# A change to a kernel

A Trainium2 kernel in raw Bass. Each change is traced through the code before it is run; then its result is given, and at the end why.

## The inputs

From the reference program:

~~~python
D_MODEL = 1024
BATCH = 1
SEQ = 256
DEPTH = 1
DEC_BATCH = 8
DEC_SEQ = 8
PAST_LEN = 2048
PAGE_SIZE = 128
MIX_WIDTH = D_MODEL
ATTN_WIDTH = MIX_WIDTH // 2
CONV_CH = MIX_WIDTH - ATTN_WIDTH
N_HEADS = 8
HEAD_DIM = ATTN_WIDTH // N_HEADS
MOBA_BLOCK = 256
MOBA_TOPK = 3
Q_CHUNK = 32
CONV_K = 31
GN_GROUPS = 8
D_FF = ((8 * D_MODEL // 3 + 255) // 256) * 256
DEEPNORM_ALPHA = (2.0 * DEPTH) ** 0.25
DEEPNORM_BETA = (8.0 * DEPTH) ** -0.25
LN_EPS = 1e-5
NEG_INF = -1e30
kernel_name = 'hymba_moba_conformer_macaron_decoder_step'
_drawn_inputs = setup_inputs
def setup_inputs(seed: int = 0) -> dict:
    key = jax.random.key(seed)
    ks = jax.random.split(key, 32)
    n_pages = PAST_LEN // PAGE_SIZE
    n_pool = (DEC_BATCH * n_pages * 5) // 4
    f32 = jnp.float32
    def nrm(k, shape, s):
        return jax.random.normal(k, shape, f32) * s
    w_in = nrm(ks[8], (DEPTH, D_MODEL, 3 * ATTN_WIDTH + 2 * CONV_CH), D_MODEL ** -0.5)
    w_in = w_in.at[:, :, 2 * ATTN_WIDTH:3 * ATTN_WIDTH].multiply(DEEPNORM_BETA)
    page_table = jax.random.permutation(ks[5], n_pool)[:DEC_BATCH * n_pages].reshape(DEC_BATCH, n_pages).astype(jnp.int32)
    return {
        'x_prompt': nrm(ks[0], (BATCH, SEQ, D_MODEL), 1.0),
        'x_sample': nrm(ks[1], (DEC_BATCH, DEC_SEQ, D_MODEL), 1.0),
        'cache_k': nrm(ks[2], (DEPTH, n_pool, N_HEADS, PAGE_SIZE, HEAD_DIM), 1.0),
        'cache_v': nrm(ks[3], (DEPTH, n_pool, N_HEADS, PAGE_SIZE, HEAD_DIM), 1.0),
        'state_conv': nrm(ks[4], (DEPTH, DEC_BATCH, CONV_K - 1, CONV_CH), 1.0),
        'page_table': page_table,
        'c_prompt': nrm(ks[6], (BATCH, D_MODEL), 1.0),
        'c_sample': nrm(ks[7], (DEC_BATCH, D_MODEL), 1.0),
        'w_ada': nrm(ks[9], (DEPTH, D_MODEL, 9 * D_MODEL), D_MODEL ** -0.5),
        'b_ada': nrm(ks[10], (DEPTH, 9 * D_MODEL), 0.02),
        'ffn1_wg': nrm(ks[11], (DEPTH, D_MODEL, D_FF), D_MODEL ** -0.5),
        'ffn1_wu': nrm(ks[12], (DEPTH, D_MODEL, D_FF), D_MODEL ** -0.5),
        'ffn1_wd': nrm(ks[13], (DEPTH, D_FF, D_MODEL), D_FF ** -0.5 * DEEPNORM_BETA),
        'w_in': w_in,
        'w_dw': nrm(ks[14], (DEPTH, CONV_K, CONV_CH), CONV_K ** -0.5),
        'b_dw': nrm(ks[15], (DEPTH, CONV_CH), 0.02),
        'gn_g': 1.0 + nrm(ks[16], (DEPTH, CONV_CH), 0.05),
        'gn_b': nrm(ks[17], (DEPTH, CONV_CH), 0.02),
        'beta_attn': 1.0 + nrm(ks[18], (DEPTH, ATTN_WIDTH), 0.05),
        'beta_conv': 1.0 + nrm(ks[19], (DEPTH, CONV_CH), 0.05),
        'w_out': nrm(ks[20], (DEPTH, MIX_WIDTH, D_MODEL), MIX_WIDTH ** -0.5 * DEEPNORM_BETA),
        'ffn2_wg': nrm(ks[21], (DEPTH, D_MODEL, D_FF), D_MODEL ** -0.5),
        'ffn2_wu': nrm(ks[22], (DEPTH, D_MODEL, D_FF), D_MODEL ** -0.5),
        'ffn2_wd': nrm(ks[23], (DEPTH, D_FF, D_MODEL), D_FF ** -0.5 * DEEPNORM_BETA),
        'ln_g': 1.0 + nrm(ks[24], (DEPTH, 3, D_MODEL), 0.05),
        'ln_b': nrm(ks[25], (DEPTH, 3, D_MODEL), 0.02),
    }
def setup_inputs(seed=0):
    import zlib
    import numpy as np
    out = dict(_drawn_inputs(seed))
    spreads = {}
    factors = {'b_dw': 8.0, 'gn_g': 7.606, 'gn_b': 22.089, 'beta_attn': 64.0, 'beta_conv': 8.0}
    for name, (base, spread) in spreads.items():
        noise = np.random.default_rng([zlib.crc32(name.encode()), seed]).standard_normal(out[name].shape)
        drawn = base * np.exp(spread * noise) if base else spread * noise
        out[name] = __import__('jax').numpy.asarray(drawn.astype(out[name].dtype))
    for name, factor in factors.items():
        out[name] = (out[name] * factor).astype(out[name].dtype)
    return out
~~~

## The kernel

This version passes the check below. Parts that the changes do not touch are left out, as marked.

~~~python
from contextlib import ExitStack
import numpy as np
import concourse.bass as bass
from concourse import mybir
F32 = mybir.dt.float32
F32R = mybir.dt.float32r
I32 = mybir.dt.int32
U32 = mybir.dt.uint32
ALU = mybir.AluOpType
ACT = mybir.ActivationFunctionType
AX = mybir.AxisListType.X
AXY = mybir.AxisListType.XY
P = 128
D = 1024
NCH = D // P
# ... lines 16 to 18 left out
T = SEQ + NS
# ... lines 20 to 33 left out
EPS = 1e-5
# ... lines 35 to 37 left out
UMAX = NCH * UC
# ... lines 39 to 41 left out
C_ID, C_SEL, C_LN, C_GN, C_REL = 0, P, P + 16, 2 * P + 16, 3 * P + 16
# ... lines 43 to 46 left out
C_M = C_RC + 8
C_EPS = C_M + 1
C_SUM = C_EPS + 1
C_SWAP = C_SUM + P
# ... lines 51 to 57 stand in the diff
    c[:, C_ID:C_ID + P] = np.eye(P)
    c[:, C_LN:C_LN + P] = 1.0 / D
    c[:, C_GN:C_GN + P] = (p[:, None] // 64 == p[None, :] // 64) / 64.0
    for at, q0, keys in ((0, 0, P), (P, P, 2 * P)):
# ... lines 62 to 70 left out
    key = np.arange(120) - 56
    ok = (key[None, :] >= 0) & (key[None, :] <= t[:, None]) & (r[:, None] == h[:, None] % 2)
    c[:, C_OWN:C_OWN + 120] = np.where(ok, m[:, None] * (key[None, :] - t[:, None]), NEG)
    c[:, C_IOTA:C_IOTA + 8] = np.arange(8)[None, :]
# ... lines 75 to 80 stand in the diff
        for r_ in range(2):
            at = C_TURN + QG * (2 * e + r_)
            c[:, at:at + QG] = ((h[:, None] == 2 * (col[None, :QG] // 8) + e) & (r[:, None] == r_) & (t[:, None] == col[None, :QG] % 8))
    c[:, C_GSUM:C_GSUM + 2] = (p[:, None] // 64 == np.arange(2)[None, :]) / 64.0
    c[:, C_GOUT:C_GOUT + P] = p[:, None] % QG == col[None, :] // 64
# ... lines 86 to 142 left out
def slot_before(phase, u):
    if phase[0] == WIN[0]:
        if u == 0:
            return -1
        return phase[0] + u - (2 if u == WIN[2] - 1 else 3)
    if phase[0] == WOUT[0]:
        return (WIN[0] + 9, WIN[0] + 8, WIN[0] + 6, WOUT[0])[u]
# ... lines 150 to 156 stand in the diff
        def sb(name, shape, dt=F32, stack=es):
            return stack.enter_context(nc.sbuf_tensor(name, shape, dt))
        def sem(name):
            return es.enter_context(nc.semaphore(name))
        bank = es.enter_context(nc.psum_tensor("bank", [P, 8, 512], F32))
        con = sb("con", [P, C_N])
        xT = sb("xT", [P, NCH, T])
        yT = sb("yT", [P, NCH, T])
        mh = sb("mh", [P, NCH, T], F32R)
        with ExitStack() as scope:
            s_even = sb("s_even", [P, NCH * T], F32, scope)
        ml = sb("ml", [P, NCH, T], F32R)
# ... lines 169 to 181 left out
        fold_g = sb("fold_g", [P, 2, NCH, 9])
        fold_b = sb("fold_b", [P, 2, NCH, 9])
        cT = sb("cT", [P, NCH, QG])
        pages = sb("pages", [1, DB * NPG], I32)
        tmp = sb("tmp", [P, 4, T])
# ... lines 187 to 194 left out
        with ExitStack() as scope:
            yrow = sb("yrow", [P, 3, D], F32, scope)
# ... lines 197 to 230 left out
        csam = tmp[:, :, :].rearrange("p a t -> p (a t)")[0:NS, 2 * T:2 * T + CC]
# ... lines 232 to 241 left out
        def kT_view(k, half):
            return kT[:, k % 2, 1024 * half:1024 * half + 1024].rearrange("p (x n q) -> p x q n", x=4, q=2)
        def bank_keys(half):
            return bank[:, 2 * half:2 * half + 2, :].rearrange("p b (x q n) -> p (b x) q n", x=2, q=2)
        ident = con[:, C_ID:C_ID + P]
        lnones = con[:, C_LN:C_LN + P]
        gnones = con[:, C_GN:C_GN + P]
        ld_c, c_t, ld_ident = sem("ld_c"), sem("c_t"), sem("ld_ident")
        ld_con, ld_par, ld_x, ld_pages, ld_state = sem("ld_con"), sem("ld_par"), sem("ld_x"), sem("ld_pages"), sem("ld_state")
        raw_in = [sem(f"raw_in{k}") for k in range(RING)]
        kv_in = [sem(f"kv_in{k}") for k in range(KV_RING)]
        w_hi, w_lo, w_used, ada_used = sem("w_hi"), sem("w_lo"), sem("w_used"), sem("ada_used")
        ada_in = [sem("ada_in0"), sem("ada_in1")]
        wo_in = [sem("wo_in0"), sem("wo_in1")]
        par_t, x_t, c_zero, c_silu, par_ready, x_in = (sem(n) for n in ("par_t", "x_t", "c_zero", "c_silu", "par_ready", "x_in"))
        ada_row, ada_t, ada_out = (sem(n) for n in ("ada_row", "ada_t", "ada_out"))
        m_ready, mh_ready, ml_ready, ax_ready, y_ready = (sem(n) for n in ("m_ready", "mh_ready", "ml_ready", "ax_ready", "y_ready"))
# ... lines 259 to 265 stand in the diff
        h_ready = [sem("h_ready1"), sem("h_ready2")]
        hh_ready = [sem("hh_ready1"), sem("hh_ready2")]
        hl_ready = [sem("hl_ready1"), sem("hl_ready2")]
        n_ready = sem("n_ready")
        dve_step, act_step, pool_step = sem("dve_step"), sem("act_step"), sem("pool_step")
        win_mm, sig_ready, glu_ready, u_out = (sem(n) for n in ("win_mm", "sig_ready", "glu_ready", "u_out"))
        tok_t, tok_out, st_t, st_in, gl_t, gl_out = (sem(n) for n in ("tok_t", "tok_out", "st_t", "st_in", "gl_t", "gl_out"))
        pad_ready, conv_ready = sem("pad_ready"), sem("conv_ready")
        ps_mm, ps_ready, pmax_ready, pexp, pp_ready, pp_t, pp_out, pv_mm, pv_out = (
            sem(n) for n in ("ps_mm", "ps_ready", "pmax_ready", "pexp", "pp_ready", "pp_t", "pp_out", "pv_mm", "pv_out"))
        q_zero, q_ready = sem("q_zero"), sem("q_ready")
        gs_copy, gsum_ready, gate_mm, nmax_ready, swap_mm, rsum_mm, ri_ready = (
            sem(n) for n in ("gs_copy", "gsum_ready", "gate_mm", "nmax_ready", "swap_mm", "rsum_mm", "ri_ready"))
        kt_ready, kt_low, kt_high, k_used, s_evac, own_ready, eb_ready, ex_ready, pt_ready, pt_evac, v_used, av_evac = (
            sem(n) for n in ("kt_ready", "kt_low", "kt_high", "k_used", "s_evac", "own_ready", "eb_ready", "ex_ready",
                             "pt_ready", "pt_evac", "v_used", "av_evac"))
        acc_ready, acc_evac, at_mm = sem("acc_ready"), sem("acc_evac"), sem("at_mm")
        conv_prompt, conv_sample = sem("conv_prompt"), sem("conv_sample")
        gm_mm, gc_ready, gq_ready, gv_mm, gs_ready, gx_ready, gy_ready = (
            sem(n) for n in ("gm_mm", "gc_ready", "gq_ready", "gv_mm", "gs_ready", "gx_ready", "gy_ready"))
        gr_ready, ge_mm = sem("gr_ready"), sem("ge_mm")
        ysum_step = sem("ysum_step")
        fold_step, fold_ready = sem("fold_step"), sem("fold_ready")
        out_t, out_row, stored = sem("out_t"), sem("out_row"), sem("stored")
        stored_early, stored_conv = sem("stored_early"), sem("stored_conv")
# ... lines 291 to 305 left out
        def page_numbers(b, engine=mybir.EngineType.SP):
            _, page = nc.values_load_multi_w_load_instructions(
# ... lines 308 to 310 left out
        def load_pages(eng, cache, kvi, page, xs=range(4)):
            slot = kv_raw(kvi)
            for x in xs:
                src = i["cache_" + cache][0][bass.ds(page[2 * x], 1)]
                if cache == "k":
                    eng.dma_start(slot[:, 512 * x:512 * x + 512], src.rearrange("a h (g r) d -> (a h g) (r d)", r=8)).then_inc(kv_in[kv_slot(kvi)], 16)
                else:
                    eng.dma_start(slot[x:P:4, :].rearrange("p (h f) -> p h f", h=NH),
                                  src.rearrange("a h (g r) d -> g (a h) (r d)", r=4)).then_inc(kv_in[kv_slot(kvi)], 16)
        @block.sync
        def _(sp):
            sp.dma_start(con[:, 0:C_LN], i["consts"][:, 0:C_LN]).then_inc(ld_ident, 16)
            def slot_of(phase, u):
                return (phase[1] + u) % RING
            def load(phase, u, src, size, wait):
# ... lines 326 to 328 left out
                sp.dma_start(raw[:, k, 0:size].rearrange("p (k c) -> p k c", c=UC), src).then_inc(raw_in[k], 16)
# ... lines 330 to 365 left out
            sp.dma_start(con[:, C_LN:C_N], i["consts"][:, C_LN:C_N]).then_inc(ld_con, 16)
# ... lines 367 to 414 left out
            for u in range(2, WOUT[2]):
                load(WOUT, u, cols(i["w_out"], slice(UC * u, UC * u + UC)), NCH * UC, (v_used, 24 + u - 1))
# ... lines 417 to 419 left out
            for n in range(6):
                half, tt = n // 3, n % 3
                w = P if tt < 2 else NS
                c = slice(512 * half, 512 * half + 512)
                sp.wait_ge(out_row, n + 1)
                dst = o["y_prompt"][0, P * tt:P * tt + P, c] if tt < 2 else o["y_sample"].rearrange("b t f -> (b t) f")[:, c]
                sp.dma_start(dst, yrow[0:w, tt, c]).then_inc(stored, 16)
# ... lines 427 to 430 left out
        def _(pool):
            def y_sums(n):
                for q in range(1, 4):
# ... lines 434 to 436 left out
                    pool.tensor_tensor(tmp[:, 3, :], yT[:, 0, :] if q == 1 else tmp[:, 3, :], yT[:, q, :], ALU.add).then_inc(ysum_step, 1)
            def late_sum(n, q):
# ... lines 439 to 443 left out
                pool.tensor_tensor(tmp[:, 3, :], yT[:, 4, :] if q == 5 else tmp[:, 3, :], yT[:, q, :], ALU.add).then_inc(ysum_step, 1)
            def square_sum(n, q):
                pool.wait_ge(sq_ready, 8 * n + q + 1)
                if q > 1:
                    pool.wait_ge(sqsum_step, 6 * n + q - 1)
                pool.tensor_tensor(tmp[:, 2, :], tmp[:, 0, :] if q == 1 else tmp[:, 2, :], tmp[:, q % 2, :], ALU.add).then_inc(sqsum_step, 1)
            def norm(n):
                y_sums(n)
                for q in range(1, 5):
                    square_sum(n, q)
                late_sum(n, 5)
# ... lines 455 to 464 stand in the diff
            pool.dma_start(prow[0:72, 0, :], i["b_ada"].rearrange("o (r f) -> (o r) f", f=P)).then_inc(ld_par, 16)
            pool.dma_start(prow[72:96, 0, :], i["ln_g"].rearrange("o j (r f) -> (o j r) f", f=P)).then_inc(ld_par, 16)
            pool.dma_start(prow[96:120, 0, :], i["ln_b"].rearrange("o j (r f) -> (o j r) f", f=P)).then_inc(ld_par, 16)
            for n, name in enumerate(("b_dw", "gn_g", "gn_b", "beta_attn", "beta_conv")):
# ... lines 469 to 474 left out
            for n in range(2):
                pool.tensor_tensor(fold_g[:, n], sc[:, n], par1[:, 72 + 8 * n:80 + 8 * n].unsqueeze(2).to_broadcast([P, 8, 9]), ALU.mult)
                ins = pool.tensor_tensor(fold_b[:, n], sc[:, n], par1[:, 96 + 8 * n:104 + 8 * n].unsqueeze(2).to_broadcast([P, 8, 9]), ALU.mult)
# ... lines 478 to 482 left out
            pool.tensor_scalar(par1[:, 72:88], par1[:, 72:88], ALPHA, None, ALU.mult)
            pool.tensor_scalar(par1[:, 96:112], par1[:, 96:112], ALPHA, None, ALU.mult).then_inc(fold_ready, 1)
# ... lines 485 to 492 left out
            for c in range(1, NCC):
                pool.wait_ge(glu_ready, c + 1)
                acc_c = yT[:, NCC + c, :]
                sam = cbuf[:, c, ST + SEQ:CB].rearrange("p (b k) -> p b k", b=DB)
                for k in range(TAPS):
                    w = dwT[:, NCC * k + c:NCC * k + c + 1]
                    to = acc_c if k == 0 else tmp[:, k % 2, :]
                    more = (par2[:, c:c + 1], ALU.mult, ALU.add) if k == 0 else (None, ALU.mult)
# ... lines 501 to 512 left out
        def _(act):
            def hi(phase, u, size=NCH * UC, more=0):
# ... lines 515 to 528 left out
                act.copy(wh(slot_w(phase, u))[:, 0:size], landed(phase, u)[:, 0:size]).then_inc(w_hi, 1)
# ... lines 530 to 536 left out
            def ada_rows(a, a_, b=4):
# ... lines 538 to 540 left out
                act.copy(rows[:, a_ % 2, :], bank[:, b + a_ % 2, 0:UC]).then_inc(ada_row, 1)
            def split_m(u):
                for n in mod_chunks(u):
                    act.wait_ge(m_ready, n + 1)
                    act.copy(mh[:, n, :], yT[:, n, :]).then_inc(mh_ready, 1)
            for u in range(ADA0):
                ada_rows(u, u)
                if u == X_AT:
                    for n in range(6):
                        act.wait_ge(x_t, n + 1)
                        tt, half = n // 2, n % 2
                        w = P if tt < 2 else NS
                        act.copy(xT[:, 4 * half:4 * half + 4, P * tt:P * tt + w],
# ... lines 554 to 558 left out
            def up(ffn, phase, down):
                gr, sr, hr, hhr = g_ready[ffn], silu_ready[ffn], h_ready[ffn], hh_ready[ffn]
                def body(pair, pair_):
# ... lines 562 to 567 left out
                    for cc in range(2):
# ... lines 569 to 574 left out
                        act.activation(tmp[:, cc, :], bank[:, cc, 0:T], ACT.Silu).then_inc(sr, 1)
# ... lines 576 to 579 left out
                    for cc in range(2):
                        act.wait_ge(hr, 2 * pair + cc + 1)
                        act.copy(hh[:, bass.ds(2 * pair + cc, 1), :].rearrange("p a t -> p (a t)"), tmp[:, 2 + cc, :]).then_inc(hhr, 1)
# ... lines 583 to 585 left out
            def square(n, q):
# ... lines 587 to 592 left out
                act.activation(tmp[:, q % 2, :], yT[:, q, :], ACT.Square).then_inc(sq_ready, 1)
# ... lines 594 to 605 left out
                        square(n, 4)
                        square(n, 5)
            def norm(n, first, meanwhile=lambda: None):
                act.wait_ge(ld_con, 16)
# ... lines 610 to 622 stand in the diff
                        act.wait_ge(m_ready, 8 * (1 + n) + q + 1)
                        act.copy(mh[:, q, :], uT[:, q, :]).then_inc(mh_ready, 1)
                    elif q % 2:
                        continue
                    act.wait_ge(xn_ready, 8 * n + q + 1)
                    act.activation(xT[:, q, :], yT[:, q, :], ACT.Identity, scale=par1[:, 72 + 8 * n + q:73 + 8 * n + q],
                                   bias=par1[:, 96 + 8 * n + q:97 + 8 * n + q]).then_inc(x_ready, 1)
# ... lines 630 to 632 left out
            def tokens_out(e):
# ... lines 634 to 636 left out
                act.copy(tok[:, :, f:f + 256], bank[:, 4, :].rearrange("p (g c) -> p g c", g=2)).then_inc(tok_out, 1)
                act.wait_ge(tok_t, 2 * e + 2)
                act.copy(sam[:, f:f + 256], bank[0:NS, 5, 0:256]).then_inc(tok_out, 1)
            def queries_spread():
                act.wait_ge(u_out, 12)
                act.wait_ge(q_zero, 2)
                for e in range(2):
                    act.copy(qo[64 * e:64 * e + 64, :, :, 24 * e:24 * e + DT].rearrange("p b m t -> p m b t"),
                             uT[64 * e:64 * e + 64, 0:NHP, SEQ:T].rearrange("p m (b t) -> p m b t", b=DB))
                for r in range(2):
                    for e in range(2):
                        at = 16 * e + 8 * r
                        ins = act.copy(qb[64 * r:64 * r + 64, :, :, :].rearrange("p b (m e) c -> p m e b c", e=2)[:, :, e, :, at:at + DT],
                                       uT[64 * e:64 * e + 64, 0:NHP, SEQ:T].rearrange("p m (b t) -> p m b t", b=DB))
                ins.then_inc(q_ready, 1)
            def glu_rows():
                act.wait_ge(gl_t, 1)
                act.copy(cout, bank[0:ST, 6, :]).then_inc(gl_out, 1)
                act.wait_ge(gl_t, 2)
                act.copy(csam, bank[0:NS, 7, :]).then_inc(gl_out, 1)
            def prompt_exp(h):
                act.wait_ge(pmax_ready, h + 1)
                for q, (a, b) in enumerate(((0, P), (P, 3 * P))):
                    ins = act.activation(ps_[:, h % 3, a:b], ps_[:, h % 3, a:b], ACT.Exp, bias=pm[:, h % 3, q:q + 1],
                                         accum_out=pz[:, h % 3, q:q + 1])
                ins.then_inc(pexp, 1)
            def prompt_turned(h):
# ... lines 664 to 666 left out
                act.copy(ppT[:, h % 2, :], bank[:, 7, 0:384]).then_inc(pp_out, 1)
            def prompt_out(m):
                act.wait_ge(pv_mm, 2 * m + 2)
                act.copy(yT[:, m, 0:SEQ], bank[:, 5, 256:512]).then_inc(pv_out, 1)
            for u, b in enumerate(WIN_ORDER):
                for cc in range(2):
# ... lines 673 to 675 left out
                    src = bank[:, 2 * (u % 2) + cc, 0:T]
                    if c >= 16:
                        act.activation(yT[:, c - 16, :], src, ACT.Sigmoid).then_inc(sig_ready, 1)
                    elif c < 4:
                        act.mul(uT[:, c, :], src, HD ** -0.5).then_inc(u_out, 1)
                    elif c < 12:
                        act.copy(uT[:, c, :], src).then_inc(u_out, 1)
# ... lines 683 to 715 left out
            def keys_low(j, between={}):
# ... lines 717 to 721 left out
                for k in range(8):
# ... lines 723 to 728 left out
                    act.copy(kT_view(k, 0), bank_keys(0)).then_inc(kt_low, 1)
# ... lines 730 to 747 left out
            def probs_turned(j):
                for r in range(4):
                    act.wait_ge(pt_ready, 5 * j + r + 1)
                    act.copy(pT[:, 512 * r:512 * r + 512], bank[:, 4 + r % 2, :]).then_inc(pt_evac, 1)
                act.wait_ge(pt_ready, 5 * j + 5)
                act.copy(po[:, :], bank[0:NS, 6, 0:2 * P]).then_inc(pt_evac, 1)
# ... lines 754 to 757 left out
            def group_squares():
                act.wait_ge(stored_conv, 16 * DB)
                for c in range(NCC):
                    act.wait_ge(gc_ready, c + 1)
                    act.activation(tmp[:, c, :], yT[:, NCC + c, :], ACT.Square).then_inc(gq_ready, 1)
# ... lines 763 to 777 left out
            act.activation(tmp[:, 0, :], bank[:, 0, 0:T], ACT.Sqrt, bias=con[:, C_EPS:C_EPS + 1]).then_inc(gs_ready, 1)
            hi(WOUT, 0)
            act.wait_ge(ge_mm, NCC)
            for c in range(NCC):
                act.wait_ge(gx_ready, c + 1)
                act.activation(tmp[:, c, :], yT[:, NCC + c, :], ACT.Silu, scale=par2[:, 4 + c:5 + c], bias=par2[:, 8 + c:9 + c]).then_inc(gy_ready, 1)
                act.wait_ge(gy_ready, c + 1)
                act.mul(mh[:, NCC + c, :], tmp[:, c, :], par2[:, 16 + c:17 + c]).then_inc(mh_ready, 1)
# ... lines 786 to 790 left out
            for c in range(NHP):
                act.mul(mh[:, c, :], yT[:, c, :], par2[:, 12 + c:13 + c]).then_inc(mh_ready, 1)
# ... lines 793 to 803 left out
        def _(dve):
            step = [0]
            def link(ins):
                ins.then_inc(dve_step, 1)
                step[0] = step[0] + 1
                dve.wait_ge(dve_step, step[0])
            def lo(phase, u, size=NCH * UC, more=0):
# ... lines 811 to 815 left out
                dve.tensor_tensor(wl(slot_w(phase, u))[:, 0:size], landed(phase, u)[:, 0:size], wh(slot_w(phase, u))[:, 0:size].bitcast(F32),
                                  ALU.subtract).then_inc(w_lo, 1)
# ... lines 818 to 827 left out
            def ada_turn(a, a_, b=6):
                dve.wait_ge(ada_t, a + 1)
                at = 2 * (ADA_ORDER[a] if isinstance(a, int) and a < len(ADA_ORDER) else a)
                dve.tensor_tensor(adaT[:, bass.ds(at, 2), :], bank[:, b + a_ % 2, 0:18].rearrange("p (c r) -> p c r", c=2),
                                  par1[:, bass.ds(at, 2)].unsqueeze(2).to_broadcast([P, 2, 9]), ALU.add).then_inc(ada_out, 1)
            def half_gate(sub):
                g = adaT[:, (3 * sub + 2) * NCH:(3 * sub + 3) * NCH, :]
                link(dve.tensor_scalar(g, g, 0.5, None, ALU.mult))
            def samples(ap):
                return ap[:, SEQ:T].rearrange("p (b t) -> p b t", b=DB)
            def vec(sub, kind, n):
                return adaT[:, (3 * sub + kind) * NCH + n, :]
            def per_seq(v):
                return v[:, 1:9].unsqueeze(2).to_broadcast([P, DB, DT])
            def modulate(sub, n):
                x, y = xT[:, n, :], yT[:, n, :]
                sc, sh = vec(sub, 1, n), vec(sub, 0, n)
                dve.tensor_scalar(y[:, 0:SEQ], x[:, 0:SEQ], sc[:, 0:1], sh[:, 0:1], ALU.mult, ALU.add)
                link(dve.tensor_tensor(samples(y), samples(x), per_seq(sc), ALU.mult))
                dve.tensor_tensor(samples(y), samples(y), per_seq(sh), ALU.add).then_inc(m_ready, 1)
            def low(n, count, src=yT):
                dve.wait_ge(mh_ready, count)
                dve.tensor_tensor(ml[:, n, :], src[:, n, :], mh[:, n, :].bitcast(F32), ALU.subtract).then_inc(ml_ready, 1)
            def add_residual(sub, n, src, ready):
                dve.wait_ge(*ready)
                g = vec(sub, 2, n)
                dve.scalar_tensor_tensor(yT[:, n, 0:SEQ], src[:, 0:SEQ], g[:, 0:1], xT[:, n, 0:SEQ], ALU.mult, ALU.add)
                link(dve.tensor_tensor(samples(yT[:, n, :]), samples(src), per_seq(g), ALU.mult))
                dve.tensor_tensor(samples(yT[:, n, :]), samples(yT[:, n, :]), samples(xT[:, n, :]), ALU.add).then_inc(y_ready, 1)
            def up(ffn, phase, down):
                sr, ur, hr, hhr, hlr = silu_ready[ffn], u_ready[ffn], h_ready[ffn], hh_ready[ffn], hl_ready[ffn]
                def body(pair, pair_):
# ... lines 860 to 868 left out
                    for cc in range(2):
# ... lines 870 to 873 left out
                        dve.tensor_tensor(tmp[:, 2 + cc, :], bank[:, 2 + cc, 0:T], tmp[:, cc, :], ALU.mult).then_inc(hr, 1)
# ... lines 875 to 877 left out
                    for cc in range(2):
                        dve.wait_ge(hhr, 2 * pair + cc + 1)
                        f = bass.ds(2 * pair + cc, 1)
                        dve.tensor_tensor(hl[:, f, :].rearrange("p a t -> p (a t)"), tmp[:, 2 + cc, :],
                                          hh[:, f, :].rearrange("p a t -> p (a t)").bitcast(F32), ALU.subtract).then_inc(hlr, 1)
                up_pairs(dve, body)
            def shift(n):
                sums = bank[:, NORM_BANKS[n][0]:NORM_BANKS[n][0] + 1, 0:T].to_broadcast([P, 2, T])
                dve.wait_ge(shift_ready, n + 1)
                for q in (2, 3):
                    x = xT[:, 2 * q:2 * q + 2, :]
                    dve.scalar_tensor_tensor(x, sums, -2.0, x, ALU.mult, ALU.add).then_inc(xs_ready, 1)
                for q in (0, 1):
                    y = yT[:, 2 * q:2 * q + 2, :]
                    dve.scalar_tensor_tensor(y, sums, -2.0, y, ALU.mult, ALU.add).then_inc(yc_ready, 1)
                dve.wait_ge(xs_ready, 2 * n + 2)
            def down(sub, phase, nxt, n0):
                dve.wait_ge(*((ax_ready, 1) if sub == 0 else (x_ready, 16)))
# ... lines 896 to 909 stand in the diff
                            add_residual(sub, n, bank[:, 4 + 2 * (nb % 2) + cc, :],
                                         (n_ready, n0 + nb + 1) if cc == 0 else (w_used, phase[0] + u + 1))
# ... lines 912 to 934 stand in the diff
                        scale(q + 1)
                    if n < 2:
                        dve.wait_ge(xn_ready, 8 * n + q + 1)
                        y, m = yT[:, q, :], uT[:, q, :]
                        g, b = fold_g[:, n, q, :], fold_b[:, n, q, :]
                        dve.tensor_scalar(m[:, 0:SEQ], y[:, 0:SEQ], g[:, 0:1], b[:, 0:1], ALU.mult, ALU.add)
                        link(dve.tensor_tensor(samples(m), samples(y), per_seq(g), ALU.mult))
# ... lines 942 to 944 left out
                    elif q % 2:
                        dve.wait_ge(xn_ready, 8 * n + q + 1)
                        dve.tensor_scalar(xT[:, q, :], yT[:, q, :], par1[:, 72 + 8 * n + q:73 + 8 * n + q],
                                          par1[:, 96 + 8 * n + q:97 + 8 * n + q], ALU.mult, ALU.add).then_inc(xd_ready, 1)
# ... lines 949 to 971 left out
            def conv_taps(first, last):
                sum_c = yT[:, NCC, :]
                for k in range(first, last):
                    sam = cbuf[:, 0, ST + SEQ:CB].rearrange("p (b k) -> p b k", b=DB)[:, :, k:k + DT]
                    w = dwT[:, NCC * k:NCC * k + 1]
                    if k == 0:
                        dve.tensor_scalar(sum_c[:, 0:SEQ], cbuf[:, 0, k:k + SEQ], w, par2[:, 0:1], ALU.mult, ALU.add).then_inc(conv_prompt, 1)
                        dve.tensor_scalar(samples(sum_c), sam, w, par2[:, 0:1], ALU.mult, ALU.add).then_inc(conv_sample, 1)
                    else:
                        dve.wait_ge(conv_prompt, k)
                        dve.scalar_tensor_tensor(sum_c[:, 0:SEQ], cbuf[:, 0, k:k + SEQ], w, sum_c[:, 0:SEQ], ALU.mult, ALU.add).then_inc(conv_prompt, 1)
                        dve.wait_ge(conv_sample, k)
                        dve.scalar_tensor_tensor(samples(sum_c), sam, w, samples(sum_c), ALU.mult, ALU.add).then_inc(conv_sample, 1)
            def prompt_scores(h):
# ... lines 986 to 989 left out
                dve.scalar_tensor_tensor(sc, con[:, C_REL:C_REL + 384], 2.0 ** -(h + 1), bank[:, 6, 0:384], ALU.mult, ALU.add).then_inc(ps_ready, 1)
# ... lines 991 to 993 left out
            def prompt_probs(h):
                dve.wait_ge(pexp, h + 1)
                link(dve.reciprocal(pr[:, h % 3, :], pz[:, h % 3, :]))
                dve.tensor_scalar(ps_[:, h % 3, 0:P], ps_[:, h % 3, 0:P], pr[:, h % 3, 0:1], None, ALU.mult)
                dve.tensor_scalar(ps_[:, h % 3, P:3 * P], ps_[:, h % 3, P:3 * P], pr[:, h % 3, 1:2], None, ALU.mult).then_inc(pp_ready, 1)
            lo(WIN, 2)
            for u, b in enumerate(WIN_ORDER):
                for cc in range(2):
# ... lines 1002 to 1006 left out
                    if win_kind(u) == 1:
# ... lines 1008 to 1010 left out
                        src = bank[:, 2 * (u % 2) + cc, :]
                        dve.tensor_tensor(cbuf[:, c, ST:ST + SEQ], src[:, 0:SEQ], yT[:, c, 0:SEQ], ALU.mult)
                        dve.tensor_tensor(cbuf[:, c, ST + SEQ:CB].rearrange("p (b k) -> p b k", b=DB)[:, :, ST:SB],
                                          samples(src), samples(yT[:, c, :]), ALU.mult).then_inc(glu_ready, 1)
# ... lines 1015 to 1023 left out
            def score_chunk(j, g):
# ... lines 1025 to 1032 left out
                dve.scalar_tensor_tensor(sc, con[:, C_POS:C_POS + 512], con[:, C_M:C_M + 1], sbk, ALU.mult, ALU.add).then_inc(s_evac, 1)
# ... lines 1034 to 1076 left out
            def blocks_added(j, b2):
                for g in range(2):
                    sc = s_two[j % 2][:, b2, 512 * g:512 * g + 512].rearrange("p (m x) -> p m x", x=4)
                    dve.tensor_tensor(sc, sc, ebase[:, b2, 4 * g:4 * g + 4].unsqueeze(1).to_broadcast([P, P, 4]), ALU.add)
# ... lines 1081 to 1083 left out
            def sums_ready(j):
                dve.wait_ge(rsum_mm, j + 1)
                dve.reciprocal(ri[:, j % 2, :], bank[:, 6, 320:322]).then_inc(ri_ready, 1)
# ... lines 1087 to 1095 left out
            for j in range(1, 4):
# ... lines 1097 to 1104 left out
                if j == 3:
                    for c in range(NCC):
                        dve.wait_ge(gm_mm, c + 1)
                        y = yT[:, NCC + c, :]
                        dve.tensor_tensor(y, y, bank[:, c, 0:T], ALU.subtract).then_inc(gc_ready, 1)
# ... lines 1110 to 1113 left out
            dve.reciprocal(tmp[:, 1, :], tmp[:, 0, :]).then_inc(gr_ready, 1)
            for c in range(NCC):
                dve.wait_ge(ge_mm, c + 1)
                y = yT[:, NCC + c, :]
                dve.tensor_tensor(y, y, bank[:, c, 0:T], ALU.mult).then_inc(gx_ready, 1)
            def low_mix(n, src, at):
                c = MIX_ORDER[n]
                dve.wait_ge(mh_ready, 16 + n + 1)
                dve.scalar_tensor_tensor(ml[:, c, :], src, par2[:, at:at + 1], mh[:, c, :].bitcast(F32), ALU.mult, ALU.subtract).then_inc(ml_ready, 1)
            lo(WOUT, 0)
            for c in range(NCC):
                low_mix(c, tmp[:, c, :], 16 + c)
            lo(WOUT, 1)
            for c in range(NHP):
                low_mix(NCC + c, yT[:, c, :], 12 + c)
            dve.wait_ge(x_ready, 8)
            for u in range(WOUT[2]):
                lo(*((WOUT, u + 2) if u < 2 else (UP2, u - 2)))
                if u == 2:
                    shift(1)
# ... lines 1134 to 1137 left out
            up(1, UP2, DN2)
            down(2, DN2, None, 8)
            norm(2)
            for n in range(6):
                dve.wait_ge(out_t, n + 1)
                half, tt = n // 3, n % 3
                w = P if tt < 2 else NS
                dve.tensor_copy(yrow[0:w, tt, 512 * half:512 * half + 512], bank[0:w, 2 + n, :]).then_inc(out_row, 1)
        @block.tensor
        def _(pe):
            pe.wait_ge(ld_ident, 16)
            pe.wait_ge(ld_c, 32)
            pe.transpose(bank[:, 0, 384:456], prow[0:72, 3, :], ident[0:72, 0:72]).then_inc(c_t, 1)
            def turn_params():
                pe.wait_ge(ld_par, 16 * 9)
                pe.transpose(bank[:, 1, 0:120], prow[0:120, 0, :], ident[0:120, 0:120])
                pe.transpose(bank[:, 1, 128:148], prow[0:20, 1, :], ident[0:20, 0:20])
                pe.transpose(bank[:, 1, 256:380], prow[0:TAPS * NCC, 2, :], ident[0:124, 0:124]).then_inc(par_t, 1)
            def turn_x():
                pe.wait_ge(ld_x, 32)
                pe.wait_ge(par_ready, 2)
                for n in range(6):
                    tt, half = n // 2, n % 2
                    w = P if tt < 2 else NS
                    if n >= 4:
                        pe.wait_ge(x_in, n - 3)
                    for c in range(4):
                        ins = pe.transpose(bank[:, n % 4, P * c:P * c + w], xrow[0:w, tt, 512 * half + P * c:512 * half + P * c + P], ident[0:w, 0:w])
                    ins.then_inc(x_t, 1)
            def ada_turn(a, a_, b=6):
# ... lines 1168 to 1170 left out
                for cc in range(2):
                    ins = pe.matmul(bank[:, b + a_ % 2, 9 * cc:9 * cc + 9], rows[:, a_ % 2, P * cc:P * cc + P], con[:, C_SEL:C_SEL + 9],
                                    start=True, stop=True)
                ins.then_inc(ada_t, 1)
            def ada_product(a, a_, src, arrived, b=4):
# ... lines 1176 to 1178 left out
                for kk in range(NCH):
                    g = QG * (kk % 4)
                    ins = pe.matmul(bank[g:g + QG, b + a_ % 2, 0:UC], cT[:, kk, :], src[:, UC * kk:UC * kk + UC], start=kk < 4, stop=kk >= 4)
# ... lines 1182 to 1216 left out
            def up(ffn, phase, ml0):
                gr, sr, ur, hr = g_ready[ffn], silu_ready[ffn], u_ready[ffn], h_ready[ffn]
                def body(pair, pair_):
                    if pair_ == 0 and ffn == 1:
                        pe.wait_ge(w_lo, phase[0] + 2)
                        products([(2 * x + cc, slot_w(phase, x), cc, ((gr, ur)[x], w_used)[cc]) for x in range(2) for cc in range(2)],
                                 m_parts(range(NCH)), lambda n: pe.wait_ge(ml_ready, ml0 + n + 1))
                        return
                    for x in range(2):
                        u, u_ = 2 * pair + x, 2 * pair_ + x
                        pe.wait_ge(w_lo, phase[0] + u + 1)
                        if pair_ == 0 and x == 0:
                            products([(cc, slot_w(phase, u_), cc, (gr, w_used)[cc]) for cc in range(2)],
                                     m_parts(range(NCH)), lambda n: pe.wait_ge(ml_ready, ml0 + n + 1))
                        for cc in range(2):
                            if pair_:
                                pe.wait_ge((sr, hr)[x], 2 * pair + cc - 1)
                            if pair_ or x:
                                ins = product(2 * x + cc, slot_w(phase, u_), cc, m_parts(range(NCH)))
# ... lines 1236 to 1243 left out
            def shift(n):
                pe.wait_ge(ld_con, 16)
                pe.wait_ge(ysum_step, 5 * n + 3)
                pe.matmul(bank[:, NORM_BANKS[n][0], 0:T], lnones, tmp[:, 3, :], start=True, stop=True).then_inc(shift_ready, 1)
            def down(ffn, phase, n0):
# ... lines 1249 to 1251 left out
                for u in range(phase[2]):
# ... lines 1253 to 1260 left out
                    for cc in range(2):
                        if nb >= 2 and third == 0:
                            pe.wait_ge(y_ready, n0 + 2 * (nb - 2) + cc + 1)
                        ready = (lambda n: pe.wait_ge(hlr, 8 * third + n + 1)) if nb == 0 and cc == 0 else None
                        parts = [(kk, hh[:, 8 * third + kk, :], hl[:, 8 * third + kk, :]) for kk in range(DN_CHUNKS[third])]
                        ins = product(4 + 2 * (nb % 2) + cc, slot_w(phase, u), cc, parts, start=third == 0, stop=third == 2, ready=ready)
                        if cc:
# ... lines 1268 to 1274 stand in the diff
            def keep_clock(b, count):
# ... lines 1276 to 1290 stand in the diff
            pe.wait_ge(ld_con, 16)
            norm(0)
            pe.wait_ge(w_lo, WIN[0] + 2)
            products([(2 * u + cc, slot_w(WIN, u), cc, (win_mm, w_used)[cc]) for u in range(2) for cc in range(2)],
                     m_parts(range(NCH)), lambda n: pe.wait_ge(ml_ready, 8 + n + 1))
            def evacuated(u, cc):
                return ((u_out, glu_ready, sig_ready)[win_kind(u)], win_count(u, cc))
            def turn_state():
                pe.wait_ge(ld_state, 32)
                for g in range(2):
                    for c in range(NCC):
                        ins = pe.transpose(bank[:, 4 + g, 120 * c:120 * c + 120], strow[:, g, P * c:P * c + P], ident[0:120, 0:120])
                    ins.then_inc(st_t, 1)
            def turn_tokens(e):
# ... lines 1305 to 1312 left out
                for pg in range(2):
                    for c in range(2):
                        ins = pe.transpose(bank[:, 4, 256 * pg + P * c:256 * pg + P * c + P], uT[:, at + c, P * pg:P * pg + P], ident)
                ins.then_inc(tok_t, 1)
                for c in range(2):
                    ins = pe.transpose(bank[0:NS, 5, P * c:P * c + P], uT[:, at + c, SEQ:T], ident)
                ins.then_inc(tok_t, 1)
            def turn_glu():
                pe.wait_ge(glu_ready, NCC)
                pe.wait_ge(ps_ready, NH)
                for c in range(NCC):
                    ins = pe.transpose(bank[0:ST, 6, P * c:P * c + P], cbuf[:, c, SEQ:SEQ + ST], ident)
# ... lines 1325 to 1327 left out
                for c in range(NCC):
                    ins = pe.transpose(bank[0:NS, 7, P * c:P * c + P], gsam[:, c, :], ident)
# ... lines 1330 to 1337 left out
            def prompt_turn(h):
# ... lines 1339 to 1341 left out
                for n in range(3):
                    ins = pe.transpose(bank[:, 7, P * n:P * n + P], ps_[:, h % 3, P * n:P * n + P], ident)
# ... lines 1344 to 1376 left out
            def turn_keys(j, k, half):
                n, slot = 8 * j + k, kv_raw(keys_at(j, k))
                if n:
                    pe.wait_ge(kt_high if half else kt_low, n)
# ... lines 1381 to 1427 left out
            def parities(ready, count, matrix, at, src, n, done):
                pe.wait_ge(ready, count)
                pe.matmul(bank[:, 6, at:at + n], con[:, matrix:matrix + P], src, start=True, stop=True).then_inc(done, 1)
# ... lines 1431 to 1504 left out
            def group_means():
# ... lines 1506 to 1508 left out
                for c in range(NCC):
                    pe.matmul(bank[:, c, 0:T], gnones, yT[:, NCC + c, :], start=True, stop=True).then_inc(gm_mm, 1)
            def group_variances():
                for c in range(NCC):
                    pe.wait_ge(gq_ready, c + 1)
                    ins = pe.matmul(bank[QG * c:QG * c + QG, 0, 0:T], con[:, C_GSUM:C_GSUM + QG], tmp[:, c, :], start=True, stop=True)
                ins.then_inc(gv_mm, 1)
            def group_scales():
                pe.wait_ge(gr_ready, 1)
                for c in range(NCC):
                    pe.matmul(bank[:, c, 0:T], con[QG * c:QG * c + QG, C_GOUT:C_GOUT + P], tmp[QG * c:QG * c + QG, 1, :],
# ... lines 1520 to 1533 left out
            for u in range(2, WOUT[2]):
                pe.wait_ge(w_lo, WOUT[0] + u + 1)
                for cc in range(2):
# ... lines 1537 to 1539 left out
                    if u == 2 and cc == 0:
                        shift(1)
            norm(1)
            up(1, UP2, 24)
            down(1, DN2, 16)
            norm(2)
            for n in range(6):
                half, tt = n // 3, n % 3
                w = P if tt < 2 else NS
                for c in range(4):
                    if tt == 0:
                        pe.wait_ge(*((xd_ready, 2 * half + c // 2 + 1) if c % 2 else (x_ready, 16 + 2 * half + c // 2 + 1)))
                    ins = pe.transpose(bank[0:w, 2 + n, P * c:P * c + P], xT[:, 4 * half + c, P * tt:P * tt + w], ident)
                ins.then_inc(out_t, 1)
_INS = ["x_prompt", "x_sample", "cache_k", "cache_v", "state_conv", "page_table", "c_prompt", "c_sample", "w_ada", "b_ada",
        "ffn1_wg", "ffn1_wu", "ffn1_wd", "w_in", "w_dw", "b_dw", "gn_g", "gn_b", "beta_attn", "beta_conv", "w_out",
        "ffn2_wg", "ffn2_wu", "ffn2_wd", "ln_g", "ln_b"]
_OUTS = [("y_prompt", (1, SEQ, D)), ("y_sample", (DB, DT, D)), ("k_prompt_new", (1, 1, SEQ // PAGE, NH, PAGE, HD)),
         ("v_prompt_new", (1, 1, SEQ // PAGE, NH, PAGE, HD)), ("conv_prompt_new", (1, 1, ST, CC)),
         ("k_sample_new", (1, DB, NH, DT, HD)), ("v_sample_new", (1, DB, NH, DT, HD)), ("conv_sample_new", (1, DB, ST, CC))]
def kernel(**inputs):
# ... lines 1561 to 1563 left out
    arrays, ins, outs = {}, {}, {}
# ... lines 1565 to 1567 left out
        ins[name] = nc.dram_tensor(f"in_{name}", a.shape, mybir.dt.from_np(a.dtype), kind="ExternalInput").ap()
# ... lines 1569 to 1572 left out
    return tuple(r.results[0][f"out_{name}"] for name, _ in _OUTS)
~~~

## The check

Each version is built for the chip and then run in the instruction-level simulator with its race detector on. The run must end, and the outputs must be finite and agree with the reference within bounds. A version can fail by a data race, a semaphore race, a deadlock, NaN or inf, wrong values, a read of memory that it has not written, or a refusal by the build. The simulator fills memory that was never written with NaN and refuses most reads of bytes that still belong to an earlier tile.

## Change 1, to the kernel above

~~~diff
--- before.py
+++ after.py
@@ -51,7 +51,8 @@
 C_TURN = C_SWAP + P
 C_GSUM = C_TURN + P
 C_GOUT = C_GSUM + QG
-C_N = C_GOUT + P
+C_EPSQ = C_GOUT + P
+C_N = C_EPSQ + 1
 def constants():
     c = np.zeros((P, C_N), np.float32)
     p = np.arange(P)
@@ -75,6 +76,7 @@
     c[:, C_RC:C_RC + 8] = m[:, None] * (BLK * np.arange(8)[None, :] - PAST + (r - t)[:, None])
     c[:, C_M] = m
     c[:, C_EPS] = EPS
+    c[:, C_EPSQ] = EPS / 4096
     c[:, C_SUM:C_SUM + P] = (h[:, None] == h[None, :]) & (t[:, None] == t[None, :])
     c[:, C_SWAP:C_SWAP + P] = (h[:, None] == h[None, :]) & (t[:, None] == t[None, :]) & (r[:, None] != r[None, :])
     for e in range(2):
@@ -150,7 +152,8 @@
     if phase[0] == UP2[0] and u < 4:
         return (WOUT[0] + 1, WOUT[0] + 2, WOUT[0] + 3, UP2[0])[u]
     return phase[0] + u - SLOTS
-NORM_BANKS = ((6, 4, 5), (4, 5, 6), (6, 4, 5))
+NORM_BANKS = ((6, 4, 5, 6, 5), (4, 5, 6, 7, 4), (6, 4, 5, 6, 5))
+HG, NSPREAD = 64, T // 2
 def build(nc, i, o):
     es = ExitStack()
     with es:
@@ -259,7 +262,8 @@
         shift_ready, xs_ready, mean_ready, yc_ready, sq_ready, sqsum_step, var_ready, std_ready, xn_ready, x_ready = (
             sem(n) for n in ("shift_ready", "xs_ready", "mean_ready", "yc_ready", "sq_ready", "sqsum_step", "var_ready", "std_ready",
                              "xn_ready", "x_ready"))
-        rest_ready, dsq_ready, vd_ready, yd_ready, pd_ready, xd_ready = (sem(n) for n in ("rest_ready", "dsq_ready", "vd_ready", "yd_ready", "pd_ready", "xd_ready"))
+        rest_ready, dsq_ready, vd_ready, yd_ready, nr_ready, spread_mm, xd_ready = (
+            sem(n) for n in ("rest_ready", "dsq_ready", "vd_ready", "yd_ready", "nr_ready", "spread_mm", "xd_ready"))
         g_ready = [sem("g_ready1"), sem("g_ready2")]
         silu_ready = [sem("silu_ready1"), sem("silu_ready2")]
         u_ready = [sem("u_ready1"), sem("u_ready2")]
@@ -455,10 +459,6 @@
                 square_sum(n, 5)
                 late_sum(n, 6)
                 square_sum(n, 6)
-                pool.wait_ge(rest_ready, n + 1)
-                pool.wait_ge(sq_ready, 8 * n + 8)
-                for q in range(4, NCH):
-                    pool.tensor_tensor(yT[:, q, :], yT[:, q, :], tmp[:, 3, :], ALU.subtract).then_inc(pd_ready, 1)
             def scale_x():
                 pool.wait_ge(h_ready[0], 2)
                 pool.tensor_scalar(xT[:, :, :], xT[:, :, :], ALPHA, None, ALU.mult).then_inc(ax_ready, 1)
@@ -610,13 +610,11 @@
                 act.activation(warm[:, :], con[:, C_EPS:C_EPS + 1], ACT.Sqrt)
                 for q in range(first, NCH):
                     square(n, q)
-                act.wait_ge(mean_ready, n + 1)
+                act.wait_ge(rest_ready, n + 1)
                 act.wait_ge(sqsum_step, 6 * n + 6)
-                act.copy(tmp[:, 3, :], bank[:, NORM_BANKS[n][1], 0:T]).then_inc(rest_ready, 1)
-                act.wait_ge(rest_ready, n + 1)
-                act.activation(tmp[:, 0, :], tmp[:, 3, :], ACT.Square).then_inc(dsq_ready, 1)
+                act.activation(tmp[:, 0, 0:NSPREAD], bank[:, NORM_BANKS[n][2], 0:NSPREAD], ACT.Square).then_inc(dsq_ready, 1)
                 act.wait_ge(vd_ready, n + 1)
-                act.activation(tmp[:, 0, :], tmp[:, 0, :], ACT.Sqrt, bias=con[:, C_EPS:C_EPS + 1]).then_inc(std_ready, 1)
+                act.activation(tmp[:, 0, 0:NSPREAD], tmp[:, 0, 0:NSPREAD], ACT.Sqrt, scale=HG ** -2.0, bias=con[:, C_EPSQ:C_EPSQ + 1]).then_inc(std_ready, 1)
                 meanwhile()
                 for q in range(NCH):
                     if n < 2:
@@ -896,14 +894,14 @@
                 for u in range(phase[2]):
                     nb, third = down_unit(u)
                     last = u == phase[2] - 1
+                    if u == 7:
+                        shift(sub)
                     if u + SLOTS < phase[2]:
                         lo_down(phase, u + SLOTS)
                     elif nxt is not None and not last:
                         lo(nxt, u + SLOTS - phase[2])
                     if phase is DN1 and u % 2 == 0:
                         ada_turn(down_ada(u), down_ada(u), b=2)
-                    if u == 6:
-                        shift(sub)
                     if third == 2:
                         for cc in range(2):
                             n = 2 * nb + cc
@@ -912,23 +910,29 @@
                             if nxt is not None and last and cc == 0:
                                 lo(nxt, u + SLOTS - phase[2])
             def norm(n):
-                d = tmp[:, 3:4, :].to_broadcast([P, 2, T])
+                d = bank[:, NORM_BANKS[n][1]:NORM_BANKS[n][1] + 1, 0:T].to_broadcast([P, 2, T])
+                scales = bank[:, NORM_BANKS[n][4]:NORM_BANKS[n][4] + 3:2, 0:NSPREAD]
+                small = (tmp[:, 0, 0:NSPREAD], tmp[:, 1, 0:NSPREAD])
                 def centre(q):
                     y = yT[:, 2 * q:2 * q + 2, :]
                     dve.tensor_tensor(y, y, d, ALU.subtract).then_inc(yd_ready, 1)
-                dve.wait_ge(rest_ready, n + 1)
-                centre(0)
                 dve.wait_ge(var_ready, n + 1)
                 dve.wait_ge(dsq_ready, n + 1)
-                dve.tensor_tensor(tmp[:, 0, :], bank[:, NORM_BANKS[n][2], 0:T], tmp[:, 0, :], ALU.subtract).then_inc(vd_ready, 1)
+                dve.tensor_tensor(small[0], bank[:, NORM_BANKS[n][3], 0:NSPREAD], small[0], ALU.subtract).then_inc(vd_ready, 1)
+                dve.wait_ge(mean_ready, n + 1)
+                centre(0)
+                dve.wait_ge(std_ready, n + 1)
+                dve.reciprocal(small[1], small[0]).then_inc(nr_ready, 1)
                 centre(1)
-                dve.wait_ge(std_ready, n + 1)
-                link(dve.reciprocal(tmp[:, 1, :], tmp[:, 0, :]))
+                dve.wait_ge(spread_mm, 2 * n + 2)
                 dve.wait_ge(fold_ready, 2)
                 def scale(q):
                     y = yT[:, q, :]
-                    dve.wait_ge(*((yd_ready, 2 * n + q // 2 + 1) if q < 4 else (pd_ready, 4 * n + q - 3)))
-                    dve.tensor_tensor(y, y, tmp[:, 1, :], ALU.mult).then_inc(xn_ready, 1)
+                    if q in (3, 5):
+                        centre(q // 2 + 1)
+                    dve.wait_ge(yd_ready, 4 * n + q // 2 + 1)
+                    y = y.rearrange("p (g t) -> p g t", g=2)
+                    dve.tensor_tensor(y, y, scales, ALU.mult).then_inc(xn_ready, 1)
                 scale(0)
                 for q in range(NCH):
                     if q + 1 < NCH:
@@ -1268,7 +1272,7 @@
                             ins.then_inc(w_used, 1)
                         elif third == 2:
                             ins.then_inc(n_ready, 1)
-                        if u == 6 and cc == 0:
+                        if u == 7 and cc == 0:
                             shift(2 * ffn)
                     if ffn == 0 and u % 2 == 0:
                         ada_turn(down_ada(u), down_ada(u), b=2)
@@ -1276,15 +1280,27 @@
                 for _ in range(count):
                     pe.matmul(bank[:, b, 0:T], lnones, con[:, C_REL:C_REL + T], start=True, stop=True)
             def norm(n):
-                _, d, e = NORM_BANKS[n]
+                _, full, rest, sq, out = NORM_BANKS[n]
+                def spread(b, src, start):
+                    for g in range(2):
+                        ins = pe.matmul(bank[HG * g:HG * g + HG, b, 0:NSPREAD], lnones[:, 0:HG], src[:, NSPREAD * g:NSPREAD * g + NSPREAD],
+                                        start=start, stop=not start)
+                    return ins
                 pe.wait_ge(ysum_step, 5 * n + 5)
-                pe.matmul(bank[:, d, 0:T], lnones, tmp[:, 3, :], start=True, stop=False)
+                pe.matmul(bank[:, full, 0:T], lnones, tmp[:, 3, :], start=True, stop=False)
+                spread(rest, tmp[:, 3, :], True)
                 pe.wait_ge(sqsum_step, 6 * n + 6)
-                pe.matmul(bank[:, e, 0:T], lnones, tmp[:, 2, :], start=True, stop=False)
+                spread(sq, tmp[:, 2, :], True)
                 pe.wait_ge(y_ready, 8 * n + 8)
-                pe.matmul(bank[:, d, 0:T], lnones, yT[:, 7, :], start=False, stop=True).then_inc(mean_ready, 1)
+                spread(rest, yT[:, 7, :], False).then_inc(rest_ready, 1)
+                pe.matmul(bank[:, full, 0:T], lnones, yT[:, 7, :], start=False, stop=True).then_inc(mean_ready, 1)
                 pe.wait_ge(sq_ready, 8 * n + 8)
-                pe.matmul(bank[:, e, 0:T], lnones, tmp[:, 1, :], start=False, stop=True).then_inc(var_ready, 1)
+                spread(sq, tmp[:, 1, :], False).then_inc(var_ready, 1)
+                keep_clock(2, 3)
+                pe.wait_ge(nr_ready, n + 1)
+                for g in range(2):
+                    pe.matmul(bank[:, out + 2 * g, 0:NSPREAD], lnones[HG * g:HG * g + HG, :], tmp[HG * g:HG * g + HG, 1, 0:NSPREAD],
+                              start=True, stop=True).then_inc(spread_mm, 1)
                 keep_clock(2, 10)
             up(0, UP1, 0)
             down(0, DN1, 0)
~~~

### Trace

1. Hunks in order.
   - A constant column `C_EPSQ` is added, and `C_N` grows by one.
   - The column is filled with `EPS / 4096`.
   - `NORM_BANKS` becomes five-wide: (shift, full, rest, sq, out). `HG` = 64. With T = 256 + 64 = 320, `NSPREAD` = 160.
   - Semaphore `pd_ready` goes; `nr_ready` and `spread_mm` come.
   - Pool loses its centring of chunks 4..7.
   - ACT squares and takes roots on 160 columns of `tmp[:, 0]`, reading the rest bank.
   - DVE `shift(sub)` moves from the end of u = 6 to the start of u = 7.
   - DVE `norm` centres from PSUM bank `full` and scales from banks `out` and `out + 2`.
   - PE `shift` moves to u = 7.
   - PE `norm` gains the `spread` products and the two broadcast products.

2. Are the constants loaded before use? `c[:, C_EPSQ] = EPS / 4096` fills the column. `con[:, C_LN:C_N]` loads it, and ACT's norm starts with `act.wait_ge(ld_con, 16)`. Closed. `con` grows by 4 bytes per partition.

3. Does moving `shift` cause a deadlock? Chunks 0..3 come from units up to u = 5, so Pool can reach `ysum_step` 5n+3 before u = 7. PE issues its shift after the first product of u = 7, and DVE waits for it before `lo_down(phase, u + SLOTS)`. `slot_before` lists UP2 unit 3 apart from the general `phase[0] + u - SLOTS`, and SLOTS reads as 2. The weight prepared after the shift is therefore unit 9, which PE does not need at u = 7. No cycle.

4. Can PE at u = 9 overwrite bank 6 while DVE's shift still reads it? For nb = 3 the product bank is 4 + 2*1 + 0 = 6. The printed wait is only `y_ready` for chunk 2. Lines 1253 to 1260 are left out and may hold a wait, so this stays unsettled.

5. The `spread` products. `bank[HG * g:HG * g + HG, b, 0:NSPREAD]` starts at partition 0 or 64, K is 128 and M is 64. The two halves write different quadrants of one bank, and the Trainium skill's PSUM page keeps `first_mm` clearing to the quadrants written. The second half's start therefore leaves the first half's bits alone. Rows 0..63 get the means of tokens 0..159, rows 64..127 those of 160..319. The layout is right.

6. Bank 6 is both shift and sq for n = 0. The sq spread waits for `sqsum_step` 6n+6. The squares summed there include later chunks, whose DVE work follows `dve.wait_ge(xs_ready, 2 * n + 2)`, and early chunks shifted through `yc_ready`. Their ACT waits are among lines 587 to 592, left out. For nb = 3, chunk 6 is also evacuated from bank 6 before it can be squared. Nothing there points to a conflict.

7. The rest bank is reused as output: bank 5 for n = 0 and 2, bank 6 (`out + 2`) for n = 1. ACT reads rest for `dsq_ready`; DVE waits for it, then gives `vd_ready`; ACT's root gives `std_ready`; DVE's reciprocal gives `nr_ready`; PE waits for that before the broadcast. Ordered. Bank 7 for n = 0 last held chunk 7's product, and `y_ready` 8n+8 orders its evacuation.

8. What magnitude do the scales have? ACT computes sqrt(var/4096 + EPS/4096) = std/64. The reciprocal is 64/std. The broadcast sums K = 64 rows with `lnones` entries of 1/1024: 64 * (64/std) / 1024 = 4/std. The old code multiplied by 1/std. Every normalised chunk comes out four times too large, and the final norm puts that directly into `y_prompt` and `y_sample`. This is a certain value fault, since `c[:, C_LN:C_LN + P] = 1.0 / D` and D = 1024.

9. DVE centring counts. `centre(0)` and `centre(1)` run before scaling, `centre(2)` inside `scale(3)`, and `centre(3)` inside `scale(5)`. `scale(4)` waits for 4n+3, `scale(6)` for 4n+4. All are already issued in queue order, so no wait hangs. The waits on `pd_ready` are gone along with its increments.

10. Operands. `scales` slices banks out and out+2: 5 and 7, or 4 and 6, giving shape [128, 2, 160] to match the regrouped `y`. Each DVE instruction has one PSUM input, which is legal. ACT reads PSUM, and no Pool operand is PSUM.

11. The new PSUM reads last much longer than before. Who next writes those banks after norm 2? PE transposes into `bank[0:w, 2 + n, ...]`, n = 0..5, banks 2..7. For n = 2 the norm uses full = 4 and out = 5, 7.

12. Walk the tail with n = 2. PE's waits exist only for tt == 0. Transpose group 0 (bank 2) waits for `x_ready` 17 and 18 and `xd_ready` 1 and 2, meaning chunks 0 to 3. Groups 1 and 2 (banks 3 and 4) wait for nothing more. On DVE, q = 3 issues `scale(4)` and then the chunk 3 output that raises `xd_ready` to 2. Only at q = 4 does it issue `scale(5)`, whose first instruction is `centre(3)`, reading bank 4 columns 0..319. Nothing orders PE's group 2 writes to bank 4 partitions 0..63 after that read.

13. Group 3 writes bank 5. Its first transpose waits only for `x_ready` 19, which is ACT's output of chunk 4. DVE still has `scale(5)`, `scale(6)` and `scale(7)` to run, each reading banks 5 and 7. Transpose c = 1 waits for `xd_ready` 3 (chunk 5), given after `scale(6)`, so `scale(7)` is unordered against even that one. A first write to bank 5 columns 0..127 overlaps the scale values of columns 0..159. `dve.wait_ge(out_t, ...)` orders evacuations only and comes after the norm. In the old code both operands were in `tmp`, so this conflict is new.

14. Could the hidden lines close it? The PE output loop and its waits are printed in full, and each wait is satisfied by an increment that precedes the reads in question. The Trainium skill's PSUM page makes a TensorE write against a VectorE read of one bank and quadrant a collision even at different columns. The race also lies on data actually used.

15. Weighing: two faults. The factor of 4 is certain but finite, and is seen only when outputs are compared. The unordered accesses to banks 4 and 5 occur during the final transposes, before that comparison, and the race detector meets them in the run. Values four times too large need not become inf, since the norms bound them. The forecast is a data race in PSUM, with wrong values as the runner-up.

Verdict before the run: it fails with a data race (chance of passing: 3 in 100).

### Result

The version failed with a data race.

~~~text
PsumBankConflict: PSUM bank conflict (core 0): PE WRITE(bank) and the earlier DVE READ(bank) both use PSUM bank 4, partitions 0-31, and nothing orders them: the earlier instruction is DVE instruction #741 and engine PE is only synchronized with DVE instructions through #740.
Prior Instruction I-5626 : DVE TensorTensor out=[dt.float32@yT_set+1920:[[2560, 128], [1, 640]]] in=[dt.float32@yT_set+1920:[[2560, 128], [1, 640]], dt.float32@bank_set+2048:[[4096, 128], [0, 2], [1, 320]]] op=AluOpType.subtract  update:S[yd_ready]++1
Current Instruction I-11210 :  PE Matmult out=[dt.float32@bank_set+2048:[[4096, 64], [1, 128]]] in=[dt.float32@con_set:[[1979, 128], [1, 128]], dt.float32@xT_set+256:[[2560, 128], [1, 64]]] start_tensor_calc=True stop_tensor_calc=True is_transpose=True tile_size=(128, 64) tile_position=(0, 0) 
~~~

## Trying a fix

Step 12 found it: DVE #741 is `centre(3)` (`yT_set+1920`) reading bank 4; PE's transpose I-11210, group 2, knows DVE through #740. Step 13's bank 5 reads, through `scale(7)`, need a wait too. Step 8's factor of 4 needs roots of std/16.

~~~diff
--- before.py
+++ after.py
@@ -77,5 +77,5 @@
     c[:, C_M] = m
     c[:, C_EPS] = EPS
-    c[:, C_EPSQ] = EPS / 4096
+    c[:, C_EPSQ] = EPS / 256
     c[:, C_SUM:C_SUM + P] = (h[:, None] == h[None, :]) & (t[:, None] == t[None, :])
     c[:, C_SWAP:C_SWAP + P] = (h[:, None] == h[None, :]) & (t[:, None] == t[None, :]) & (r[:, None] != r[None, :])
@@ -615,5 +615,5 @@
                 act.activation(tmp[:, 0, 0:NSPREAD], bank[:, NORM_BANKS[n][2], 0:NSPREAD], ACT.Square).then_inc(dsq_ready, 1)
                 act.wait_ge(vd_ready, n + 1)
-                act.activation(tmp[:, 0, 0:NSPREAD], tmp[:, 0, 0:NSPREAD], ACT.Sqrt, scale=HG ** -2.0, bias=con[:, C_EPSQ:C_EPSQ + 1]).then_inc(std_ready, 1)
+                act.activation(tmp[:, 0, 0:NSPREAD], tmp[:, 0, 0:NSPREAD], ACT.Sqrt, scale=(HG / D) ** 2.0, bias=con[:, C_EPSQ:C_EPSQ + 1]).then_inc(std_ready, 1)
                 meanwhile()
                 for q in range(NCH):
@@ -1563,4 +1563,8 @@
                 half, tt = n // 3, n % 3
                 w = P if tt < 2 else NS
+                if n == 2:
+                    pe.wait_ge(yd_ready, 12)
+                if n == 3:
+                    pe.wait_ge(xn_ready, 24)
                 for c in range(4):
                     if tt == 0:
~~~

`yd_ready` rises four times a norm, so 12 is the last centring and frees bank 4; `xn_ready` 24 is `scale(7)` and frees banks 5 and 7. DVE reaches both before it waits for any `out_t`, so no cycle forms. With (64/1024) squared, the reciprocal is 16/std and the broadcast gives 64 * 16 / 1024 = 1/std. The remaining risks are a left-out use of these semaphores and a value fault that the race hid. Chance of passing: 85 in 100.

The patched version passed the check.

The run confirms that two waits close the race and that the new constants give values within bounds; the patched version was not run on a chip. The factor of 4 was never run alone, so neither the two hunks for it nor the `xn_ready` wait is proven singly. The patch cures both faults and keeps the change. It gives up overlap: the transposes of group 2 wait for the last centring, and those of group 3 for the last scaling.

## Why change 1 failed

The Trainium skill's PSUM page gives the deciding rule: two engines' accesses to one bank and quadrant must be ordered, a write against a read included. Had they overlapped on a chip, the page has a collision error and wrong reads.

Before the change, both late operands sat in `tmp`, and DVE's PSUM read in the norm came before the root.

For the second fault, a product with a matrix of one repeated entry, over rows that hold equal values, multiplies by rows summed times the entry, here 64/1024, so the prescale must be its inverse, 16.

The trace in hindsight. The forecast of a data race was right. Step 12 decided it, and step 8's arithmetic is the second fault, which the failing run stopped before showing.

Step 14 is false in "each wait is satisfied by an increment that precedes the reads in question": group 3's c = 3 waits for `xd_ready` 4, chunk 7's output, which follows every read. It comes after c = 0 may already have written bank 5, so the race of step 13 stands.

Step 3's value for SLOTS was inferred from `slot_before`, since its definition is left out. Steps 4 and 6 rested partly on left-out lines. The patched version leaves the mid-kernel `shift` untouched and passes, which settles those doubts for the simulator.

To carry over. When an operand moves from SBUF to being read straight from a PSUM bank, list the accesses by other engines that come next to the same bank and quadrant. Check that each is ordered, directly or through other waits, after the last read, here by the increments that the last `centre` and the last `scale` themselves give. When a matmul with a matrix of one repeated entry spreads values that are equal over the rows it sums, multiply the rows summed by the matrix entry and by the prescale: the result must be the factor wanted, here 1.
